# A change to a kernel

A Trainium2 kernel in Tile for eight cores. Each change is traced through the code before it is run; then its result is given, and at the end why.

## The inputs

From the reference program:

~~~python
D_MODEL = 1024
BATCH = 1
SEQ = 1024
DEPTH = 1
MEM_TOKENS = 256
N_MEM_HEADS = 4
DH_MEM = 128
MEM_WIDTH = N_MEM_HEADS * DH_MEM
N_DIFF_HEADS = 8
DH_DIFF = 64
DIFF_Q_WIDTH = N_DIFF_HEADS * 2 * DH_DIFF
DIFF_V_WIDTH = N_DIFF_HEADS * 2 * DH_DIFF
Q_BLOCK = 128
POOL_WINDOWS = (2, 4, 8, 16)
POOL_GROUPS = len(POOL_WINDOWS)
POOL_GROUP_WIDTH = 128
POOL_WIDTH = POOL_GROUPS * POOL_GROUP_WIDTH
N_BRANCHES = 3
IN_COLS = 2 * DIFF_Q_WIDTH + DIFF_V_WIDTH + POOL_WIDTH + MEM_WIDTH + N_BRANCHES * D_MODEL
D_FF = 2816
CONV_WIDTH = 3
NORM_EPS = 1e-6
kernel_name = "hybrid_diffattn_pool_memxattn_convffn"
_drawn_inputs = setup_float32
def setup_float32(seed: int = 0) -> dict:
    key = jax.random.key(0)
    ks = jax.random.split(key, 24)
    def nrm(k, shape, scale):
        return jax.random.normal(k, shape, jnp.float32) * scale
    def gain(k, n):
        return 1.0 + nrm(k, (DEPTH, n), 0.05)
    return {
        "x": nrm(ks[0], (BATCH, SEQ, D_MODEL), 1.0),
        "mem": nrm(ks[1], (BATCH, MEM_TOKENS, D_MODEL), 1.0),
        "norm_mix_pre": gain(ks[2], D_MODEL),
        "w_in": nrm(ks[3], (DEPTH, D_MODEL, IN_COLS), D_MODEL ** -0.5),
        "lambda_q1": nrm(ks[4], (DEPTH, DH_DIFF), 0.1),
        "lambda_k1": nrm(ks[5], (DEPTH, DH_DIFF), 0.1),
        "lambda_q2": nrm(ks[6], (DEPTH, DH_DIFF), 0.1),
        "lambda_k2": nrm(ks[7], (DEPTH, DH_DIFF), 0.1),
        "subln_g": gain(ks[8], 2 * DH_DIFF),
        "w_attn_branch": nrm(ks[9], (DEPTH, DIFF_V_WIDTH, D_MODEL), DIFF_V_WIDTH ** -0.5),
        "pool_w": nrm(ks[10], (DEPTH, POOL_GROUPS, POOL_GROUP_WIDTH, POOL_GROUP_WIDTH), POOL_GROUP_WIDTH ** -0.5),
        "pool_scale": gain(ks[11], POOL_WIDTH),
        "w_pool_branch": nrm(ks[12], (DEPTH, POOL_WIDTH, D_MODEL), POOL_WIDTH ** -0.5),
        "norm_mem": gain(ks[13], D_MODEL),
        "w_mem_kv": nrm(ks[14], (DEPTH, D_MODEL, 2 * MEM_WIDTH), D_MODEL ** -0.5),
        "w_mem_branch": nrm(ks[15], (DEPTH, MEM_WIDTH, D_MODEL), MEM_WIDTH ** -0.5),
        "w_out": nrm(ks[16], (DEPTH, D_MODEL, D_MODEL), D_MODEL ** -0.5),
        "norm_mix_post": gain(ks[17], D_MODEL),
        "norm_ffn_pre": gain(ks[18], D_MODEL),
        "w_up": nrm(ks[19], (DEPTH, D_MODEL, 2 * D_FF), D_MODEL ** -0.5),
        "conv_w": nrm(ks[20], (DEPTH, CONV_WIDTH, 2 * D_FF), CONV_WIDTH ** -0.5),
        "conv_b": nrm(ks[21], (DEPTH, 2 * D_FF), 0.02),
        "w_down": nrm(ks[22], (DEPTH, D_FF, D_MODEL), D_FF ** -0.5),
        "norm_ffn_post": gain(ks[23], D_MODEL),
    }
def setup_float32(seed=0):
    import zlib
    import numpy as np
    out = dict(_drawn_inputs(seed))
    spreads = {}
    factors = {'lambda_k1': 17.188,
     'lambda_q2': 20.771,
     'norm_mem': 8.0,
     'conv_b': 3.316,
     'subln_g': 8.0,
     'pool_scale': 8.0}
    for name, (base, spread) in spreads.items():
        noise = np.random.default_rng([zlib.crc32(name.encode()), seed]).standard_normal(out[name].shape)
        drawn = base * np.exp(spread * noise) if base else spread * noise
        out[name] = __import__('jax').numpy.asarray(drawn.astype(out[name].dtype))
    for name, factor in factors.items():
        out[name] = (out[name] * factor).astype(out[name].dtype)
    return out
def setup_inputs():
    return {k: jnp.asarray(v).astype(jnp.bfloat16) for k, v in setup_float32(0).items()}
~~~

## The kernel

This version passes the check below. Parts that the changes do not touch are left out, as marked.

~~~python
from concourse import bass, mybir
from concourse.masks import make_identity
BF = mybir.dt.bfloat16
F32 = mybir.dt.float32
ALU = mybir.AluOpType
ACTF = mybir.ActivationFunctionType
AX = mybir.AxisListType
S, D, EPS = 1024, 1024, 1e-6
KB = D // 128
PAD = 18
WIN = 146
HW = 130
SLOT = 196
DFF = 2816
NEG = -1.0e30
def input_shard_spec():
    return {}
def kernel(tc, ins, outs):
    nc = tc.nc
    pid = nc.partition_id()
    groups = [list(range(8))]
    DEP = mybir.DependencyInfo(mybir.DependencyClass.Sync, mybir.DependencyReason.DATA)
    ORD = mybir.DependencyInfo(mybir.DependencyClass.NoSync, mybir.DependencyReason.DATA)
    def after(b, a, info=DEP):
        tc.add_manual_dep(b.ins, a.ins.name, info, reason="kernel order")
# ... lines 26 to 34 left out
    V, A, G, T, SY = nc.vector, nc.scalar, nc.gpsimd, nc.tensor, nc.sync
    from contextlib import ExitStack
    with ExitStack() as st:
        cst = st.enter_context(tc.tile_pool(name="cst", bufs=1))
        wts = st.enter_context(tc.tile_pool(name="wts", bufs=9))
        sm = st.enter_context(tc.tile_pool(name="sm", bufs=4))
        psg = st.enter_context(tc.tile_pool(name="psg", bufs=2, space=bass.MemoryType.PSUM))
        psf = st.enter_context(tc.tile_pool(name="psf", bufs=1, space=bass.MemoryType.PSUM))
        psh = st.enter_context(tc.tile_pool(name="psh", bufs=1, space=bass.MemoryType.PSUM))
        p1 = ExitStack()
        ph1 = p1.enter_context(tc.tile_pool(name="ph1", bufs=1))
        pe = ExitStack()
        xst = pe.enter_context(tc.tile_pool(name="xst", bufs=1))
        wmk = ph1.tile([128, 2, KB, 128], BF, name="wmk")
        wmq = ph1.tile([128, KB, 128], BF, name="wmq")
        hGm = ph1.tile([128, 8, KB, 32], BF, name="hGm")
        memT = ph1.tile([128, KB, 256], BF, name="memT")
        qT = ph1.tile([128, S], BF, name="qT")
        kT = ph1.tile([128, S], BF, name="kT")
        v = ph1.tile([128, 8, 128], BF, name="v")
        bias = ph1.tile([128, 1024], F32, name="bias")
        ob = ph1.tile([128, 8, 128], BF, name="ob")
        kTm = ph1.tile([128, 256], BF, name="kTm")
        vm = ph1.tile([128, 2, 128], BF, name="vm")
        qTm = ph1.tile([128, 512], BF, name="qTm")
        Pm = ph1.tile([128, 4, 256], BF, name="Pm")
        PTm = ph1.tile([128, 2, 512], BF, name="PTm")
        wu_p = ph1.tile([128, KB, 512], BF, name="wu_p")
        hw = ph1.tile([128, KB, WIN], BF, name="hw")
        u = ph1.tile([128, 4, WIN], F32, name="u")
        cnt = ph1.tile([128, 32], F32, name="cnt")
        cnt0 = ph1.tile([128, 32], F32, name="cnt0")
        ic = ph1.tile([128, 4, HW], F32, name="ic")
        ic0 = ph1.tile([128, 4, 32], F32, name="ic0")
        pp = ph1.tile([128, 4, HW], BF, name="pp")
        wsum = [ph1.tile([128, 4, WIN], F32, name=f"ws{g}") for g in range(2)]
        ptm = ph1.tile([128, HW], F32, name="ptm")
        snd = ph1.tile([128, 8, SLOT], BF, name="snd")
        wg = ph1.tile([128, KB, 384], BF, name="wg")
        hG = [ph1.tile([128, 8, 4, 128], BF, name=f"hG{p}") for p in range(2)]
        snd2 = ph1.tile([128, 8, 3, HW], BF, name="snd2")
        mh = pid // 2
        half = pid % 2
        xo = cst.tile([128, D], BF, name="xo")
        SY.dma_start(out=xo[:], in_=x[bass.ds(pid * 128, 128), :])
        xm = cst.tile([64, D], BF, name="xm")
        gcA = cst.tile([16, 128], BF, name="gcA")
        V.memset(xm[:], 0.0)
        A.dma_start(out=gcA[0:8, :], in_=ins["norm_mix_pre"][0, :].rearrange("(b p) -> b p", p=128))
        A.dma_start(out=gcA[8:16, :], in_=ins["norm_mem"][0, :].rearrange("(b p) -> b p", p=128))
        SY.dma_start(out=xm[0:PAD, :], in_=x[bass.ds((pid * 128 + 1024 - PAD) % 1024, PAD), :])
        SY.dma_start(out=xm[32:64, :], in_=ins["mem"][0, bass.ds(pid * 32, 32), :])
        ident = cst.tile([128, 128], BF, name="ident")
        make_identity(nc, ident[:])
        mhalf = cst.tile([128, 1], F32, name="mhalf")
        G.memset(mhalf[:], -0.5)
        i8 = cst.tile([128, 8], F32, name="i8")
        G.iota(i8[:], pattern=[[1, 8]], base=0, channel_multiplier=0, allow_small_or_imprecise_dtypes=True)
        epst = cst.tile([128, 1], F32, name="epst")
        V.memset(epst[:], EPS)
        warm = sm.tile([128, 1], F32, name="warm")
        A.activation(warm[:], epst[:], ACTF.Exp)
        wqkv = xst.tile([128, 3, KB, 128], BF, name="wqkv")
        for j in range(3):
            SY.dma_start(out=wqkv[:, j], in_=w_in[:, :, bass.ds(pid * 128 + j * 1024, 128)])
        def rstd_col(ss, scale, name, eps=EPS):
            if eps is not None:
                a = sm.tile([128, 1], F32, name=name + "_a", tag="rs_a")
                G.tensor_scalar(a[:], ss, scale, eps, op0=ALU.mult, op1=ALU.add)
                ss = a[:]
            b = sm.tile([128, 1], F32, name=name + "_b", tag="rs_b")
            G.tensor_tensor(b[:], ss, mhalf[:], op=ALU.pow)
            return b
        hmask = cst.tile([128, 1], F32, name="hmask")
        V.tensor_scalar(hmask[:], i8[:, bass.ds(pid, 1)], 1.0, None, op0=ALU.min)
        gcp = cst.tile([128, 16], F32, name="gcp")
        tp = psh.tile([128, 1024], BF, name="tpva", tag="h")
        T.transpose(tp[:, 0:16], gcA[:], ident[0:16, 0:16])
        A.copy(gcp[:], tp[:, 0:16])
        jk = xn = xst.tile([128, D], BF, name="xn")
        ssa = sm.tile([128, 2], F32, name="ssa")
# ... lines 116 to 118 left out
        var = sm.tile([128, 1], F32, name="var")
        V.scalar_tensor_tensor(var[:], ssa[:, 0:1], 1.0 / D, ssa[:, 1:2], op0=ALU.mult, op1=ALU.add)
        rso = sm.tile([128, 1], F32, name="rso")
        G.tensor_tensor(rso[:], var[:], mhalf[:], op=ALU.pow)
        V.tensor_scalar(xn[:], xo[:], rso[:], None, op0=ALU.mult)
        tpx = psg.tile([128, KB, 128], BF, name="tpx", tag="g")
        for k in range(KB):
            T.transpose(tpx[:, k], xn[:, k * 128:(k + 1) * 128], ident[:])
        gx = gcp[:, 0:8].unsqueeze(2)
        gm = gcp[:, 8:16].unsqueeze(2)
        hs = [xst.tile([128, 4, 128], BF, name=f"hs{p}") for p in range(2)]
        hm_s = xst.tile([128, KB, 32], BF, name="hm_s")
        V.tensor_tensor(hs[0][:], tpx[:, 0:4], gx[:, 0:4].broadcast_to([128, 4, 128]), op=ALU.mult)
        for k in range(4, 8):
            last = A.activation(hs[1][:, k - 4], tpx[:, k], ACTF.Copy, scale=gcp[:, k:k + 1])
        ssm = sm.tile([64, 1], F32, name="ssm")
        jm = xmn = xst.tile([64, D], BF, name="xmn")
        z = V.tensor_tensor_reduce(jm[:], xm[:], xm[:], 1.0 / D, EPS, op0=ALU.mult, op1=ALU.add, accum_out=ssm[:])
        after(z, last)
        rsm = sm.tile([64, 1], F32, name="rsm")
        G.tensor_tensor(rsm[:], ssm[:], mhalf[0:64, :], op=ALU.pow)
        V.tensor_scalar(rsm[0:32, :], rsm[0:32, :], hmask[0:32, :], None, op0=ALU.mult)
        V.tensor_scalar(xmn[:], xm[:], rsm[:], None, op0=ALU.mult)
        tpm = psg.tile([128, KB, 64], BF, name="tpm", tag="g")
        for k in range(KB):
            T.transpose(tpm[:, k], xmn[:, k * 128:(k + 1) * 128], ident[0:64, 0:64])
        V.tensor_tensor(hm_s[:], tpm[:, :, 32:64], gm.broadcast_to([128, KB, 32]), op=ALU.mult)
        with tc.collective(replica_groups=groups, shared_outs=[hG[0][:], hG[1][:], hGm[:]], sems=3) as cc:
            for p, (dst, src) in enumerate(((hG[0], hs[0]), (hG[1], hs[1]), (hGm, hm_s))):
                cc.remote_dma_broadcast_einops(dst[:].rearrange("p r k t -> p r (k t)"), src[:].rearrange("p k t -> p (k t)"),
                                               remote_sem=cc.sems[p], repeat="R p f -> S p R f")
            for p, dst in enumerate((hG[0], hG[1], hGm)):
                cc.wait_inc(cc.sems[p], 16, acquire=[dst[:]])
            trig = cc.triggers[1]
        V.tensor_tensor(hw[:, :, 0:PAD], tpm[:, :, 0:PAD], gx.broadcast_to([128, KB, PAD]), op=ALU.mult)
        for p in range(2):
            V.tensor_copy(hw[:, 4 * p:4 * p + 4, PAD:WIN], hs[p][:])
        bulk = []
        def load(out, in_, first=None, cuts=1):
            n = out.shape[1]
            for c in range(cuts):
                a, b = n * c // cuts, n * (c + 1) // cuts
                d = SY.dma_start(out=out[:, a:b], in_=in_[:, a:b])
                if first is not None and c == 0:
                    after(d, first)
                if len(bulk) >= 4:
                    after(d, bulk[-4])
                bulk.append(d)
# ... lines 167 to 170 left out
        lamv = cst.tile([128, 4, 64], BF, name="lamv")
        for j, nm in enumerate(("lambda_q1", "lambda_k1", "lambda_q2", "lambda_k2")):
            after(SY.dma_start(out=lamv[:, j], in_=ins[nm][0:1, :].broadcast_to([128, 64])), trig)
        gcol = cst.tile([128, 128], BF, name="gcol")
        z = G.memset(gcol[:], 0.0)
        after(z, last)
        rows = {}
        r = 0
        for nm, src, n in (
            ("subln", ins["subln_g"][0, :], 1),
            ("mix_post", ins["norm_mix_post"][0, :], 8),
            ("ffn_pre", ins["norm_ffn_pre"][0, :], 8),
            ("pool_scale", ins["pool_scale"][0, :], 4),
            ("conv_b", ins["conv_b"][0, :], 44),
# ... lines 185 to 189 left out
        pw = cst.tile([128, 4, 128], BF, name="pw")
        load(pw[:], ins["pool_w"][0, :, :, :].rearrange("g c d -> c g d"))
        cwr = cst.tile([44, 3, 128], BF, name="cwr")
        after(SY.dma_start(out=cwr[:], in_=ins["conv_w"][0, :, :].rearrange("j (b p) -> b j p", p=128)), trig)
        rcv = cst.tile([128, 8, SLOT], BF, name="rcv")
        rcv2 = cst.tile([128, 24, HW], BF, name="rcv2")
        rcv2v = rcv2[:].rearrange("p (r j) f -> p r j f", r=8)
        slt = cst.tile([128, 8], F32, name="slt")
# ... lines 198 to 200 left out
        sl = cst.tile([128, 1], F32, name="sl")
# ... lines 202 to 210 left out
        ones = cst.tile([128, 128], BF, name="ones")
# ... lines 212 to 214 left out
        ps_s = pss.enter_context(tc.tile_pool(name="pss", bufs=2, space=bass.MemoryType.PSUM))
        pqk = [ps_s.tile([128, 1024], F32, name=f"pqk{j}", tag="S") for j in range(2)]
        for p in range(2):
            for j in range(2):
                for kk in range(4):
                    for hh in range(2):
                        T.matmul(pqk[j][:, hh * 512:(hh + 1) * 512].rearrange("p (r t) -> p r t", r=4),
                                 lhsT=wqkv[:, j, 4 * p + kk, :], rhs=hG[p][:, 4 * hh:4 * hh + 4, kk],
                                 start=(p == 0 and kk == 0), stop=(p == 1 and kk == 3))
        A.activation(qT[:], pqk[0][:], ACTF.Copy, scale=0.125)
        V.tensor_copy(kT[:], pqk[1][:])
        for grp in (1, 0):
            ps = psg.tile([128, 4, 128], F32, name=f"psv{grp}", tag="g")
            for i in range(4):
                for k in range(KB):
                    T.matmul(ps[:, i, :], lhsT=hG[k // 4][:, grp * 4 + i, k % 4], rhs=wqkv[:, 2, k, :],
                             start=(k == 0), stop=(k == KB - 1))
            if grp:
                A.copy(v[:, grp * 4:(grp + 1) * 4, :], ps[:])
            else:
                vev = V.tensor_copy(v[:, grp * 4:(grp + 1) * 4, :], ps[:])
        lj = xst.tile([128, 64], F32, name="lj")
        ls = cst.tile([128, 2], F32, name="ls")
# ... lines 238 to 240 left out
        le = cst.tile([128, 2], F32, name="le")
        A.activation(le[:], ls[:], ACTF.Exp)
        nlam = cst.tile([128, 1], F32, name="nlam")
        V.scalar_tensor_tensor(nlam[:], le[:, 1:2], -0.2, le[:, 0:1], op0=ALU.add, op1=ALU.subtract)
        gc = cst.tile([128, 128], F32, name="gc")
        tp = psh.tile([128, 1024], BF, name="tpv", tag="h")
        z = T.transpose(tp[:, 0:128], gcol[:], ident[:])
        after(z, vev)
        V.tensor_copy(gc[:], tp[:, 0:128])
        def col(nm, b):
            return gc[:, rows[nm] + b:rows[nm] + b + 1]
        def cols(nm, b0, b1, w):
            return gc[:, rows[nm] + b0:rows[nm] + b1].unsqueeze(2).broadcast_to([128, b1 - b0, w])
        sub8 = cst.tile([128, 1], F32, name="sub8")
# ... lines 255 to 257 left out
        att = pss.enter_context(tc.tile_pool(name="att", bufs=2, reuse_waits="tile"))
        oss = sm.tile([128, 8], F32, name="oss")
        Pt, Lt = {}, {}
        def scores(i):
            W = 128 * (i + 1)
            l = sm.tile([128, 2], F32, name=f"l{i}", tag="l")
            Ps, Ss = [], []
            for c in range(2):
                Ss.append(ps_s.tile([128, 1024], F32, name=f"S{i}{c}", tag="S"))
            for a in range(0, W, 512):
                b = min(W, a + 512)
                for c in range(2):
                    T.matmul(Ss[c][:, a:b], lhsT=qT[c * 64:(c + 1) * 64, i * 128:(i + 1) * 128],
                             rhs=kT[c * 64:(c + 1) * 64, a:b], start=True, stop=True)
            for c in range(2):
                t = att.tile([128, 1024], F32, name=f"t{i}{c}", tag="t")
                nm = sm.tile([128, 1], F32, name=f"nm{i}{c}", tag="nm")
                V.tensor_tensor_reduce(t[:, 0:W], Ss[c][:, 0:W], bias[:, 896 - 128 * i:1024], -1.0, 3.0e38,
                                       op0=ALU.add, op1=ALU.min, accum_out=nm[:])
                P = att.tile([128, 1024], BF, name=f"P{i}{c}", tag=f"P{c}")
                A.activation(P[:, 0:W], t[:, 0:W], ACTF.Exp, bias=nm[:], scale=-1.0, accum_out=l[:, c:c + 1])
                Ps.append(P)
            Pt[i], Lt[i] = Ps, l
        def values(i):
            Ps, l = Pt[i], Lt[i]
            rc = sm.tile([128, 2], F32, name=f"rc{i}", tag="rc")
            V.reciprocal(rc[:], l[:])
            dg = att.tile([128, 2, 128], BF, name=f"dg{i}", tag="dg")
            V.tensor_scalar(dg[:, 0], ident[:], rc[:, 0:1], None, op0=ALU.mult)
            V.tensor_scalar(dg[:, 1], ident[:], rc[:, 1:2], nlam[:], op0=ALU.mult, op1=ALU.mult)
            AT = att.tile([128, 8, 128], BF, name=f"AT{i}", tag="AT")
            for q0 in range(0, i + 1, 4):
                q1 = min(i + 1, q0 + 4)
                ps = psg.tile([128, 4, 128], F32, name=f"psat{i}{q0}", tag="g")
                for kb in range(q0, q1):
                    T.matmul(ps[:, kb - q0], lhsT=Ps[0][:, kb * 128:(kb + 1) * 128], rhs=dg[:, 0], start=True, stop=False)
                    T.matmul(ps[:, kb - q0], lhsT=Ps[1][:, kb * 128:(kb + 1) * 128], rhs=dg[:, 1], start=False, stop=True)
                if i % 2 == 0 or q0:
                    A.copy(AT[:, q0:q1], ps[:, 0:q1 - q0])
                else:
                    V.tensor_copy(AT[:, q0:q1], ps[:, 0:q1 - q0])
            o = psg.tile([128, 512], F32, name=f"o{i}", tag="g")
            for kb in range(i + 1):
                T.matmul(o[:, 0:128], lhsT=AT[:, kb], rhs=v[:, kb], start=(kb == 0), stop=(kb == i))
            A.copy(ob[:, i], o[:, 0:128])
            jk = sm.tile([128, 128], BF, name=f"ajk{i}", tag="ajk", bufs=2)
            V.tensor_tensor_reduce(jk[:], ob[:, i], ob[:, i], 1.0 / 128, EPS, op0=ALU.mult, op1=ALU.add, accum_out=oss[:, i:i + 1])
        def finish(a, b):
            n = b - a
            rs = sm.tile([128, 8], F32, name=f"ors{a}")
            G.tensor_tensor(rs[:, a:b], oss[:, a:b], mhalf[:].broadcast_to([128, n]), op=ALU.pow)
            V.tensor_tensor(ob[:, a:b], ob[:, a:b], rs[:, a:b].unsqueeze(2).broadcast_to([128, n, 128]), op=ALU.mult)
            tp = psh.tile([128, 8, 128], BF, name=f"tpa{a}", tag="h")
            for i in range(a, b):
                T.transpose(tp[:, i - a], ob[:, i], ident[:])
            A.activation(snd[:, a:b, 2:HW], tp[:, 0:n], ACTF.Copy, scale=sub8[:])
            c = min(b, 7)
            V.tensor_copy(snd[:, a + 1:c + 1, 0:2], snd[:, a:c, 128:130])
        def gate(j):
            for hh in range(2):
                ps = psf.tile([128, 4, 128], F32, name=f"psg{j}{hh}", tag="f")
                for k in range(KB):
                    T.matmul(ps[:], lhsT=wg[:, k, j * 128:(j + 1) * 128], rhs=hG[k // 4][:, 4 * hh:4 * hh + 4, k % 4],
                             start=(k == 0), stop=(k == KB - 1))
                tanh = A.activation(snd2[:, 4 * hh:4 * hh + 4, j, 2:HW], ps[:], ACTF.Tanh, scale=0.5)
            V.tensor_copy(snd2[:, 1:8, j, 0:2], snd2[:, 0:7, j, 128:130])
            return tanh
# ... lines 325 to 331 left out
        ps = psh.tile([128, 2, 256], F32, name="pskm", tag="h")
# ... lines 333 to 340 left out
        ps = psh.tile([128, 512], F32, name="psqm", tag="h")
        for k in range(KB):
            T.matmul(ps[:].rearrange("p (r j) -> p r j", r=8), lhsT=wmq[:, k, :], rhs=hG[k // 4][:, :, k % 4, bass.ds(half * 64, 64)], start=(k == 0), stop=(k == KB - 1))
        A.activation(qTm[:], ps[:], ACTF.Copy, scale=128.0 ** -0.5)
        scores(3)
        values(4)
        nmm = sm.tile([128, 4], F32, name="nmm")
        lm = sm.tile([128, 4], F32, name="lm")
        for tpr in range(2):
            ps = psh.tile([128, 2, 256], F32, name=f"pssm{tpr}", tag="h")
# ... lines 351 to 357 left out
        rlm = sm.tile([128, 4], F32, name="rlm")
# ... lines 359 to 366 left out
        tp = psh.tile([128, 2, 512], BF, name="tppm", tag="h")
# ... lines 368 to 371 left out
        ps = psh.tile([128, 512], F32, name="psom", tag="h")
# ... lines 373 to 381 left out
        with tc.collective(replica_groups=groups, shared_outs=[rcv[:]], sems=1) as cc:
            cc.remote_dma_broadcast_einops(rcv[:], snd[:], remote_sem=cc.sems[0], rearrange="R p S f -> S p R f")
            cc.wait_inc(cc.sems[0], 16, acquire=[rcv[:]])
        gate(0)
        gate(1)
        pid128 = sm.tile([128, 1], F32, name="pid128")
# ... lines 388 to 396 left out
        for gp in range(2):
            ps = psf.tile([128, 2, 256], F32, name=f"psu{gp}", tag="f")
# ... lines 399 to 413 left out
        yp = cst.tile([128, 4, HW], BF, name="yp")
        for g in range(4):
            ps = psh.tile([128, 512], F32, name=f"psyp{g}", tag="h")
# ... lines 417 to 419 left out
        with tc.collective(replica_groups=groups, shared_outs=[rcv2[:]], sems=1) as cc:
            cc.remote_dma_broadcast_einops(rcv2[:].rearrange("p (r j) f -> p r (j f)", r=8), snd2[:].rearrange("p s j f -> p s (j f)"),
                                           remote_sem=cc.sems[0], rearrange="R p S f -> S p R f")
            cc.wait_inc(cc.sems[0], 16, acquire=[rcv2[:]])
        pss.close()
        p1.close()
        psi = st.enter_context(tc.tile_pool(name="psi", bufs=4, space=bass.MemoryType.PSUM))
        pha = st.enter_context(tc.tile_pool(name="pha", bufs=1, reuse_waits="tile"))
        wtb = st.enter_context(tc.tile_pool(name="wtb", bufs=7, reuse_waits="tile"))
        ph2 = st.enter_context(tc.tile_pool(name="ph2", bufs=1, reuse_waits="tile"))
        def wtile(name, shape, early):
            return (wts if early else wtb).tile(shape, BF, name=name, tag="w")
# ... lines 432 to 439 left out
        gpost = ph2.tile([128, D], BF, name="gpost")
# ... lines 441 to 443 left out
        wup = []
# ... lines 445 to 449 left out
        SY.dma_start(out=gpost[:], in_=ins["norm_ffn_post"][0:1, :].broadcast_to([128, D]))
# ... lines 451 to 456 left out
        cw = cst.tile([128, 3, 44], F32, name="cw")
        tp2 = psg.tile([128, 3, 64], BF, name="tpc", tag="g")
# ... lines 459 to 461 left out
        xT = pha.tile([128, KB, HW], F32, name="xT", tag="xT")
        tp = psg.tile([128, KB, 128], BF, name="tpxo", tag="g")
# ... lines 464 to 466 left out
        tph = psg.tile([128, KB, 32], BF, name="tpxh", tag="g")
        for k in range(KB):
            T.transpose(tph[:, k], xm[0:32, k * 128:(k + 1) * 128], ident[0:32, 0:32])
        V.tensor_scalar(xT[:, :, 0:2], tph[:, :, 16:18], hmask[:], None, op0=ALU.mult)
        xTb = pha.tile([128, KB, HW], BF, name="xTb")
        G.tensor_copy(xTb[:], xT[:])
        sx = pha.tile([128, KB, HW], BF, name="sx")
        G.tensor_tensor(sx[:], xT[:], xT[:], op=ALU.mult)
        xg = pha.tile([128, KB, HW], BF, name="xg")
        G.tensor_tensor(xg[:], xT[:], cols("ffn_pre", 0, KB, HW), op=ALU.mult)
        gh = cst.tile([128, KB], F32, name="gh")
        G.tensor_scalar(gh[:], gc[:, rows["mix_post"]:rows["mix_post"] + 8], 0.5, None, op0=ALU.mult)
        gf = cst.tile([128, KB], F32, name="gf")
        G.tensor_tensor(gf[:], gh[:], gc[:, rows["ffn_pre"]:rows["ffn_pre"] + 8], op=ALU.mult)
        twos = cst.tile([128, 128], BF, name="twos")
        G.memset(twos[:], 2.0)
        om = pha.tile([128, 4, HW], BF, name="om")
# ... lines 484 to 487 left out
        mix = ph2.tile([128, KB, HW], BF, name="mix")
        tgv = rcv2[:].rearrange("p (b d) f -> p d b f", b=3)
        for d in range(KB):
            ps = psi.tile([128, 3, HW], F32, name=f"psb{d}", tag="i")
# ... lines 492 to 498 left out
            m3 = ph2.tile([128, 3, HW], BF, name=f"m3{d}", tag="m3", bufs=3)
            V.scalar_tensor_tensor(m3[:], tgv[:, d], 1.0, ps[:], op0=ALU.add, op1=ALU.mult)
            ma = ph2.tile([128, HW], BF, name=f"ma{d}", tag="ma", bufs=3)
            V.tensor_tensor(ma[:], m3[:, 0], m3[:, 1], op=ALU.add)
            V.tensor_tensor(mix[:, d], ma[:], m3[:, 2], op=ALU.add)
        yg = ph2.tile([128, KB, HW], BF, name="yg")
        sy = ph2.tile([128, KB, HW], BF, name="sy", tag="sy")
        sxy = ph2.tile([128, KB, HW], BF, name="sxy", tag="sxy")
        syy = ph2.tile([128, KB, HW], BF, name="syy", tag="sq")
        s_y = psg.tile([128, HW], F32, name="s_y", tag="g")
        s_x = psg.tile([128, HW], F32, name="s_x", tag="g")
        for k in range(KB):
            T.matmul(s_x[:], lhsT=ones[:], rhs=sx[:, k], start=(k == 0), stop=(k == KB - 1))
        mx = ph2.tile([128, HW], F32, name="mx")
# ... lines 513 to 515 left out
        s_xy = psh.tile([128, HW], F32, name="s_xy", tag="h")
        s_yy = psf.tile([128, HW], F32, name="s_yy", tag="f")
        yf = ph2.tile([128, KB, HW], BF, name="yf")
        for d0, d1 in ((0, 3), (3, 6), (6, 7), (7, 8)):
            ps = psi.tile([128, 3, HW], F32, name=f"pso{d0}", tag="i")
            for d in range(d0, d1):
                for k in range(KB):
                    T.matmul(ps[:, d - d0], lhsT=wo[d // 4][:, k, (d % 4) * 128:(d % 4 + 1) * 128], rhs=mix[:, k],
                             start=(k == 0), stop=(k == KB - 1))
            z = A.activation(sy[:, d0:d1], ps[:, 0:d1 - d0], ACTF.Square, scale=0.5)
            after(z, table, ORD)
            V.tensor_tensor(yg[:, d0:d1], ps[:, 0:d1 - d0], gh[:, d0:d1].unsqueeze(2).broadcast_to([128, d1 - d0, HW]), op=ALU.mult)
            V.tensor_tensor(sxy[:, d0:d1], yg[:, d0:d1], xTb[:, d0:d1], op=ALU.mult)
            V.tensor_tensor(syy[:, d0:d1], yg[:, d0:d1], yg[:, d0:d1], op=ALU.mult)
            for d in range(d0, d1):
                A.activation(yf[:, d], ps[:, d - d0], ACTF.Copy, scale=gf[:, d:d + 1])
            for dst, sq, w in ((s_y, sy, ones), (s_xy, sxy, twos), (s_yy, syy, ones)):
                for d in range(d0, d1):
                    T.matmul(dst[:], lhsT=w[:], rhs=sq[:, d], start=(d == 0), stop=(d == 7))
        def rsqrt_mean(s, nm):
            lv = ph2.tile([128, HW], F32, name=nm + "l")
            a = A.activation(lv[:], s, ACTF.Ln, scale=1.0 / D, bias=epst[:])
            after(a, table, ORD)
            r = ph2.tile([128, HW], F32, name=nm)
            A.activation(r[:], lv[:], ACTF.Exp, scale=-0.5)
            return r, lv
        r1, l1 = rsqrt_mean(s_y[:], "r1")
        r1h = ph2.tile([128, HW], BF, name="r1h")
        A.activation(r1h[:], l1[:], ACTF.Exp, scale=-0.5)
        q1 = ph2.tile([128, HW], F32, name="q1")
# ... lines 546 to 548 left out
        q4i = V.tensor_tensor(q1[:], q1[:], mx[:], op=ALU.add)
        l2 = q1
        A.activation(l2[:], q1[:], ACTF.Ln, scale=1.0 / D, bias=epst[:])
        r2 = ph2.tile([128, HW], BF, name="r2")
# ... lines 553 to 555 left out
        h2 = ph2.tile([128, KB, HW], BF, name="h2")
        def bc(r, n):
            return r[:].unsqueeze(1).broadcast_to([128, n, HW])
        for e in range(2):
            E = G if e else V
            z = E.tensor_tensor(yf[:, 4 * e:4 * e + 4], yf[:, 4 * e:4 * e + 4], bc(r1h, 4), op=ALU.mult)
            if e == 0:
                after(z, q4i, ORD)
            pool_last = E.tensor_tensor(yf[:, 4 * e:4 * e + 4], yf[:, 4 * e:4 * e + 4], xg[:, 4 * e:4 * e + 4], op=ALU.add)
        for e in range(2):
            h2i = V.tensor_tensor(h2[:, 4 * e:4 * e + 4], yf[:, 4 * e:4 * e + 4], bc(r2, 4), op=ALU.mult)
        x1 = ph2.tile([128, KB, HW], F32, name="x1", tag="x1")
        z = G.tensor_tensor(x1[:], yg[:], bc(r1, KB), op=ALU.mult)
        after(z, pool_last, ORD)
        G.tensor_tensor(x1[:], x1[:], xT[:], op=ALU.add)
        act = ph2.tile([128, 22, 128], BF, name="act")
        def up_mm(blk, ps, k0, k1, js=(0, 1)):
            for j in js:
                for k in range(k0, k1):
                    mm = T.matmul(ps[:, j], lhsT=wup[blk // 2][:, k, j, (blk % 2) * 128:(blk % 2 + 1) * 128], rhs=h2[:, k],
                                  start=(k == 0), stop=(k == KB - 1))
            return mm
        for c in range(11):
            for tt in range(2):
                blk = c * 2 + tt
                if blk == 0 or blk > 3:
                    ps = psi.tile([128, 2, HW], F32, name=f"psf{blk}", tag="i")
                if blk == 0:
                    first = [ps] + [psi.tile([128, 2, HW], F32, name=f"psf{b}", tag="i") for b in range(1, 4)]
                    for k0 in (0, 4):
                        for b in range(4):
                            up_mm(b, first[b], k0, k0 + 4, (0,))
                    for b in range(4):
                        up_mm(b, first[b], 0, KB, (1,))
                elif blk < 4:
                    ps = first[blk]
                else:
                    mm = up_mm(blk, ps, 0, KB)
                    if blk == 8:
                        up8 = mm
                res = []
                for j in range(2):
                    bi = j * 22 + blk
                    t0 = ph2.tile([128, 128], F32, name=f"c0{blk}{j}", tag=f"c0{j}", bufs=3)
                    z = A.activation(t0[:], ps[:, j, 0:128], ACTF.Identity, scale=cw[:, 0, bi:bi + 1], bias=col("conv_b", bi))
                    after(z, table2, ORD)
                    t1 = ph2.tile([128, 128], F32, name=f"c1{blk}{j}", tag=f"c1{j}", bufs=3)
                    V.scalar_tensor_tensor(t1[:], ps[:, j, 1:129], cw[:, 1, bi:bi + 1], t0[:], op0=ALU.mult, op1=ALU.add)
                    t2 = ph2.tile([128, 128], BF, name=f"c2{blk}{j}", tag=f"c2{j}", bufs=4)
                    V.scalar_tensor_tensor(t2[:], ps[:, j, 2:130], cw[:, 2, bi:bi + 1], t1[:], op0=ALU.mult, op1=ALU.add)
                    res.append(t2)
                ge = ph2.tile([128, 128], BF, name=f"ge{blk}", tag="ge", bufs=3)
                A.activation(ge[:], res[0][:], ACTF.Gelu_apprx_tanh)
                G.tensor_tensor(act[:, blk], ge[:], res[1][:], op=ALU.mult)
        x1b = ph2.tile([128, KB, HW], BF, name="x1b", tag="sy")
        G.tensor_copy(x1b[:, :, 0:128], x1[:, :, 2:HW])
        tp = psg.tile([128, KB, 128], BF, name="tpr", tag="g")
        for k in range(KB):
            after(T.transpose(tp[:, k], x1b[:, k, 0:128], ident[:]), up8, ORD)
        x1t = ph2.tile([128, D], BF, name="x1t")
        A.copy(x1t[:], tp[:].rearrange("p k t -> p (k t)"))
        mine = ph2.tile([128, KB * HW], BF, name="mine", tag="sxy")
        ff = pha.tile([128, KB * HW], F32, name="ff", tag="xT")
        ss2 = sm.tile([128, 2], F32, name="ss2")
        pd = [psg.tile([128, 512], F32, name=f"psd{j}", tag="g") for j in range(2)]
# ... lines 621 to 623 left out
        for j in range(2):
            jk = ph2.tile([128, 512], BF, name=f"fjk{j}", tag="fjk", bufs=1)
            A.activation(jk[:], pd[j][:], ACTF.Square, accum_out=ss2[:, j:j + 1])
            V.tensor_tensor(ff[:, j * 512:(j + 1) * 512], pd[j][:], gpost[:, j * 512:(j + 1) * 512], op=ALU.mult)
        sst = sm.tile([128, 1], F32, name="sst")
        G.tensor_tensor(sst[:], ss2[:, 0:1], ss2[:, 1:2], op=ALU.add)
        rf = rstd_col(sst[:], 1.0 / D, "f")
        for j in range(2):
            V.scalar_tensor_tensor(mine[:, j * 512:(j + 1) * 512], ff[:, j * 512:(j + 1) * 512], rf[:],
                                   x1t[:, j * 512:(j + 1) * 512], op0=ALU.mult, op1=ALU.add)
        every = [wtb.tile([128, 8, 512], BF, name=f"every{j}", tag="w") for j in range(2)]
        with tc.collective(replica_groups=groups, shared_outs=[e[:] for e in every], sems=2) as cc:
            for j in range(2):
                cc.remote_dma_broadcast_einops(every[j][:], mine[:, j * 512:(j + 1) * 512], remote_sem=cc.sems[j], repeat="R p f -> S p R f")
            for j in range(2):
                cc.wait_inc(cc.sems[j], 16, acquire=[every[j][:]])
        ov = outs[0][0, :, :].rearrange("(r p) f -> p r f", p=128)
        for j in range(2):
            SY.dma_start(out=ov[:, :, j * 512:(j + 1) * 512], in_=every[j][:])
~~~

## The check

Each version is built for the chip and then run in the instruction-level simulator with its race detector on. The run must end, and the outputs must be finite and agree with the reference within bounds. A version can fail by a data race, a semaphore race, a deadlock, NaN or inf, wrong values, a read of memory that it has not written, or a refusal by the build. The simulator fills memory that was never written with NaN and refuses most reads of bytes that still belong to an earlier tile. Tile gives a tile its slot at its first write; tiles of one tag take their slots in the order in which the code first writes them, while other ready work may be reordered; a deadlock over slots is found when the kernel is built.

## Change 1, to the kernel above

~~~diff
--- before.py
+++ after.py
@@ -1,4 +1,7 @@
 from concourse import bass, mybir
+from concourse.kernels.custom_comms.operand import DstId, remote_transfer
+from concourse.libnrt import (TRN2_NUM_CORES_PER_NODE, PhysicalAddress, get_dma_mask_from_physical,
+                              logical_to_physical_core_id)
 from concourse.masks import make_identity
 BF = mybir.dt.bfloat16
 F32 = mybir.dt.float32
@@ -71,7 +74,7 @@
         ptm = ph1.tile([128, HW], F32, name="ptm")
         snd = ph1.tile([128, 8, SLOT], BF, name="snd")
         wg = ph1.tile([128, KB, 384], BF, name="wg")
-        hG = [ph1.tile([128, 8, 4, 128], BF, name=f"hG{p}") for p in range(2)]
+        hG = [ph1.tile([128, 8, 2, 128], BF, name=f"hG{p}") for p in range(4)]
         snd2 = ph1.tile([128, 8, 3, HW], BF, name="snd2")
         mh = pid // 2
         half = pid % 2
@@ -120,17 +123,19 @@
         V.scalar_tensor_tensor(var[:], ssa[:, 0:1], 1.0 / D, ssa[:, 1:2], op0=ALU.mult, op1=ALU.add)
         rso = sm.tile([128, 1], F32, name="rso")
         G.tensor_tensor(rso[:], var[:], mhalf[:], op=ALU.pow)
-        V.tensor_scalar(xn[:], xo[:], rso[:], None, op0=ALU.mult)
-        tpx = psg.tile([128, KB, 128], BF, name="tpx", tag="g")
-        for k in range(KB):
-            T.transpose(tpx[:, k], xn[:, k * 128:(k + 1) * 128], ident[:])
+        dro = xst.tile([128, 128], BF, name="dro")
+        V.tensor_scalar(dro[:], ident[:], rso[:], None, op0=ALU.mult)
+        tpx = [psg.tile([128, 4, 128], F32, name=f"tpx{p}", tag="g") for p in range(2)]
+        for k in range(KB):
+            T.matmul(tpx[k // 4][:, k % 2], lhsT=xo[:, k * 128:(k + 1) * 128], rhs=dro[:], start=True, stop=True)
         gx = gcp[:, 0:8].unsqueeze(2)
         gm = gcp[:, 8:16].unsqueeze(2)
-        hs = [xst.tile([128, 4, 128], BF, name=f"hs{p}") for p in range(2)]
+        hs = [xst.tile([128, 2, 128], BF, name=f"hs{p}") for p in range(4)]
         hm_s = xst.tile([128, KB, 32], BF, name="hm_s")
-        V.tensor_tensor(hs[0][:], tpx[:, 0:4], gx[:, 0:4].broadcast_to([128, 4, 128]), op=ALU.mult)
-        for k in range(4, 8):
-            last = A.activation(hs[1][:, k - 4], tpx[:, k], ACTF.Copy, scale=gcp[:, k:k + 1])
+        for p in (0, 2):
+            V.tensor_tensor(hs[p][:], tpx[p // 2][:, 0:2], gx[:, 2 * p:2 * p + 2].broadcast_to([128, 2, 128]), op=ALU.mult)
+            for k in (2, 3):
+                last = A.activation(hs[p + 1][:, k - 2], tpx[p // 2][:, k], ACTF.Copy, scale=gcp[:, 2 * p + k:2 * p + k + 1])
         ssm = sm.tile([64, 1], F32, name="ssm")
         jm = xmn = xst.tile([64, D], BF, name="xmn")
         z = V.tensor_tensor_reduce(jm[:], xm[:], xm[:], 1.0 / D, EPS, op0=ALU.mult, op1=ALU.add, accum_out=ssm[:])
@@ -139,20 +144,21 @@
         G.tensor_tensor(rsm[:], ssm[:], mhalf[0:64, :], op=ALU.pow)
         V.tensor_scalar(rsm[0:32, :], rsm[0:32, :], hmask[0:32, :], None, op0=ALU.mult)
         V.tensor_scalar(xmn[:], xm[:], rsm[:], None, op0=ALU.mult)
-        tpm = psg.tile([128, KB, 64], BF, name="tpm", tag="g")
+        tpm = psh.tile([128, KB, 64], BF, name="tpm", tag="h")
         for k in range(KB):
             T.transpose(tpm[:, k], xmn[:, k * 128:(k + 1) * 128], ident[0:64, 0:64])
         V.tensor_tensor(hm_s[:], tpm[:, :, 32:64], gm.broadcast_to([128, KB, 32]), op=ALU.mult)
-        with tc.collective(replica_groups=groups, shared_outs=[hG[0][:], hG[1][:], hGm[:]], sems=3) as cc:
-            for p, (dst, src) in enumerate(((hG[0], hs[0]), (hG[1], hs[1]), (hGm, hm_s))):
+        with tc.collective(replica_groups=groups, shared_outs=[t[:] for t in hG] + [hGm[:]], sems=5) as cc:
+            pairs = list(zip(hG + [hGm], hs + [hm_s]))
+            for p, (dst, src) in enumerate(pairs):
                 cc.remote_dma_broadcast_einops(dst[:].rearrange("p r k t -> p r (k t)"), src[:].rearrange("p k t -> p (k t)"),
                                                remote_sem=cc.sems[p], repeat="R p f -> S p R f")
-            for p, dst in enumerate((hG[0], hG[1], hGm)):
+            for p, (dst, src) in enumerate(pairs):
                 cc.wait_inc(cc.sems[p], 16, acquire=[dst[:]])
-            trig = cc.triggers[1]
+            trig = cc.triggers[3]
         V.tensor_tensor(hw[:, :, 0:PAD], tpm[:, :, 0:PAD], gx.broadcast_to([128, KB, PAD]), op=ALU.mult)
-        for p in range(2):
-            V.tensor_copy(hw[:, 4 * p:4 * p + 4, PAD:WIN], hs[p][:])
+        for p in range(4):
+            V.tensor_copy(hw[:, 2 * p:2 * p + 2, PAD:WIN], hs[p][:])
         bulk = []
         def load(out, in_, first=None, cuts=1):
             n = out.shape[1]
@@ -214,20 +220,20 @@
         pss = ExitStack()
         ps_s = pss.enter_context(tc.tile_pool(name="pss", bufs=2, space=bass.MemoryType.PSUM))
         pqk = [ps_s.tile([128, 1024], F32, name=f"pqk{j}", tag="S") for j in range(2)]
-        for p in range(2):
+        for p in range(4):
             for j in range(2):
-                for kk in range(4):
+                for kk in range(2):
                     for hh in range(2):
                         T.matmul(pqk[j][:, hh * 512:(hh + 1) * 512].rearrange("p (r t) -> p r t", r=4),
-                                 lhsT=wqkv[:, j, 4 * p + kk, :], rhs=hG[p][:, 4 * hh:4 * hh + 4, kk],
-                                 start=(p == 0 and kk == 0), stop=(p == 1 and kk == 3))
+                                 lhsT=wqkv[:, j, 2 * p + kk, :], rhs=hG[p][:, 4 * hh:4 * hh + 4, kk],
+                                 start=(p == 0 and kk == 0), stop=(p == 3 and kk == 1))
         A.activation(qT[:], pqk[0][:], ACTF.Copy, scale=0.125)
         V.tensor_copy(kT[:], pqk[1][:])
         for grp in (1, 0):
             ps = psg.tile([128, 4, 128], F32, name=f"psv{grp}", tag="g")
             for i in range(4):
                 for k in range(KB):
-                    T.matmul(ps[:, i, :], lhsT=hG[k // 4][:, grp * 4 + i, k % 4], rhs=wqkv[:, 2, k, :],
+                    T.matmul(ps[:, i, :], lhsT=hG[k // 2][:, grp * 4 + i, k % 2], rhs=wqkv[:, 2, k, :],
                              start=(k == 0), stop=(k == KB - 1))
             if grp:
                 A.copy(v[:, grp * 4:(grp + 1) * 4, :], ps[:])
@@ -317,7 +323,7 @@
             for hh in range(2):
                 ps = psf.tile([128, 4, 128], F32, name=f"psg{j}{hh}", tag="f")
                 for k in range(KB):
-                    T.matmul(ps[:], lhsT=wg[:, k, j * 128:(j + 1) * 128], rhs=hG[k // 4][:, 4 * hh:4 * hh + 4, k % 4],
+                    T.matmul(ps[:], lhsT=wg[:, k, j * 128:(j + 1) * 128], rhs=hG[k // 2][:, 4 * hh:4 * hh + 4, k % 2],
                              start=(k == 0), stop=(k == KB - 1))
                 tanh = A.activation(snd2[:, 4 * hh:4 * hh + 4, j, 2:HW], ps[:], ACTF.Tanh, scale=0.5)
             V.tensor_copy(snd2[:, 1:8, j, 0:2], snd2[:, 0:7, j, 128:130])
@@ -340,7 +346,7 @@
         V.tensor_copy(vm[:], ps[:, 1].rearrange("p (m d) -> p m d", m=2))
         ps = psh.tile([128, 512], F32, name="psqm", tag="h")
         for k in range(KB):
-            T.matmul(ps[:].rearrange("p (r j) -> p r j", r=8), lhsT=wmq[:, k, :], rhs=hG[k // 4][:, :, k % 4, bass.ds(half * 64, 64)], start=(k == 0), stop=(k == KB - 1))
+            T.matmul(ps[:].rearrange("p (r j) -> p r j", r=8), lhsT=wmq[:, k, :], rhs=hG[k // 2][:, :, k % 2, bass.ds(half * 64, 64)], start=(k == 0), stop=(k == KB - 1))
         A.activation(qTm[:], ps[:], ACTF.Copy, scale=128.0 ** -0.5)
         scores(3)
         values(4)
@@ -469,15 +475,14 @@
             T.transpose(tph[:, k], xm[0:32, k * 128:(k + 1) * 128], ident[0:32, 0:32])
         V.tensor_scalar(xT[:, :, 0:2], tph[:, :, 16:18], hmask[:], None, op0=ALU.mult)
         xTb = pha.tile([128, KB, HW], BF, name="xTb")
-        G.tensor_copy(xTb[:], xT[:])
+        A.copy(xTb[:], xT[:])
         sx = pha.tile([128, KB, HW], BF, name="sx")
-        G.tensor_tensor(sx[:], xT[:], xT[:], op=ALU.mult)
+        A.activation(sx[:], xT[:], ACTF.Square)
         xg = pha.tile([128, KB, HW], BF, name="xg")
         G.tensor_tensor(xg[:], xT[:], cols("ffn_pre", 0, KB, HW), op=ALU.mult)
-        gh = cst.tile([128, KB], F32, name="gh")
-        G.tensor_scalar(gh[:], gc[:, rows["mix_post"]:rows["mix_post"] + 8], 0.5, None, op0=ALU.mult)
+        gp = gc[:, rows["mix_post"]:rows["mix_post"] + 8]
         gf = cst.tile([128, KB], F32, name="gf")
-        G.tensor_tensor(gf[:], gh[:], gc[:, rows["ffn_pre"]:rows["ffn_pre"] + 8], op=ALU.mult)
+        G.tensor_tensor(gf[:], gp, gc[:, rows["ffn_pre"]:rows["ffn_pre"] + 8], op=ALU.mult)
         twos = cst.tile([128, 128], BF, name="twos")
         G.memset(twos[:], 2.0)
         om = pha.tile([128, 4, HW], BF, name="om")
@@ -499,8 +504,9 @@
             m3 = ph2.tile([128, 3, HW], BF, name=f"m3{d}", tag="m3", bufs=3)
             V.scalar_tensor_tensor(m3[:], tgv[:, d], 1.0, ps[:], op0=ALU.add, op1=ALU.mult)
             ma = ph2.tile([128, HW], BF, name=f"ma{d}", tag="ma", bufs=3)
-            V.tensor_tensor(ma[:], m3[:, 0], m3[:, 1], op=ALU.add)
-            V.tensor_tensor(mix[:, d], ma[:], m3[:, 2], op=ALU.add)
+            E = V if d == 7 else G
+            E.tensor_tensor(ma[:], m3[:, 0], m3[:, 1], op=ALU.add)
+            E.tensor_tensor(mix[:, d], ma[:], m3[:, 2], op=ALU.add)
         yg = ph2.tile([128, KB, HW], BF, name="yg")
         sy = ph2.tile([128, KB, HW], BF, name="sy", tag="sy")
         sxy = ph2.tile([128, KB, HW], BF, name="sxy", tag="sxy")
@@ -515,20 +521,23 @@
         after(table, z, ORD)
         s_xy = psh.tile([128, HW], F32, name="s_xy", tag="h")
         s_yy = psf.tile([128, HW], F32, name="s_yy", tag="f")
-        yf = ph2.tile([128, KB, HW], BF, name="yf")
+        yf = [ph2.tile([128, 4, HW], BF, name=f"yf{e}") for e in range(2)]
         for d0, d1 in ((0, 3), (3, 6), (6, 7), (7, 8)):
             ps = psi.tile([128, 3, HW], F32, name=f"pso{d0}", tag="i")
             for d in range(d0, d1):
                 for k in range(KB):
                     T.matmul(ps[:, d - d0], lhsT=wo[d // 4][:, k, (d % 4) * 128:(d % 4 + 1) * 128], rhs=mix[:, k],
                              start=(k == 0), stop=(k == KB - 1))
-            z = A.activation(sy[:, d0:d1], ps[:, 0:d1 - d0], ACTF.Square, scale=0.5)
+            yb = ph2.tile([128, 3, HW], BF, name=f"yb{d0}", tag="yb", bufs=3)
+            n = d1 - d0
+            z = A.activation(yb[:, 0:n], ps[:, 0:n], ACTF.Copy, scale=0.5)
             after(z, table, ORD)
-            V.tensor_tensor(yg[:, d0:d1], ps[:, 0:d1 - d0], gh[:, d0:d1].unsqueeze(2).broadcast_to([128, d1 - d0, HW]), op=ALU.mult)
+            A.activation(sy[:, d0:d1], yb[:, 0:n], ACTF.Square)
+            V.tensor_tensor(yg[:, d0:d1], yb[:, 0:n], gp[:, d0:d1].unsqueeze(2).broadcast_to([128, n, HW]), op=ALU.mult)
             V.tensor_tensor(sxy[:, d0:d1], yg[:, d0:d1], xTb[:, d0:d1], op=ALU.mult)
             V.tensor_tensor(syy[:, d0:d1], yg[:, d0:d1], yg[:, d0:d1], op=ALU.mult)
             for d in range(d0, d1):
-                A.activation(yf[:, d], ps[:, d - d0], ACTF.Copy, scale=gf[:, d:d + 1])
+                A.activation(yf[d // 4][:, d % 4], yb[:, d - d0], ACTF.Copy, scale=gf[:, d:d + 1])
             for dst, sq, w in ((s_y, sy, ones), (s_xy, sxy, twos), (s_yy, syy, ones)):
                 for d in range(d0, d1):
                     T.matmul(dst[:], lhsT=w[:], rhs=sq[:, d], start=(d == 0), stop=(d == 7))
@@ -557,52 +566,45 @@
         def bc(r, n):
             return r[:].unsqueeze(1).broadcast_to([128, n, HW])
         for e in range(2):
-            E = G if e else V
-            z = E.tensor_tensor(yf[:, 4 * e:4 * e + 4], yf[:, 4 * e:4 * e + 4], bc(r1h, 4), op=ALU.mult)
-            if e == 0:
-                after(z, q4i, ORD)
-            pool_last = E.tensor_tensor(yf[:, 4 * e:4 * e + 4], yf[:, 4 * e:4 * e + 4], xg[:, 4 * e:4 * e + 4], op=ALU.add)
-        for e in range(2):
-            h2i = V.tensor_tensor(h2[:, 4 * e:4 * e + 4], yf[:, 4 * e:4 * e + 4], bc(r2, 4), op=ALU.mult)
+            z = V.tensor_tensor(yf[e][:], yf[e][:], bc(r1h, 4), op=ALU.mult)
+            after(z, q4i if e == 0 else h2i, ORD)
+            V.tensor_tensor(yf[e][:], yf[e][:], xg[:, 4 * e:4 * e + 4], op=ALU.add)
+            h2i = V.tensor_tensor(h2[:, 4 * e:4 * e + 4], yf[e][:], bc(r2, 4), op=ALU.mult)
         x1 = ph2.tile([128, KB, HW], F32, name="x1", tag="x1")
         z = G.tensor_tensor(x1[:], yg[:], bc(r1, KB), op=ALU.mult)
-        after(z, pool_last, ORD)
         G.tensor_tensor(x1[:], x1[:], xT[:], op=ALU.add)
         act = ph2.tile([128, 22, 128], BF, name="act")
-        def up_mm(blk, ps, k0, k1, js=(0, 1)):
-            for j in js:
-                for k in range(k0, k1):
-                    mm = T.matmul(ps[:, j], lhsT=wup[blk // 2][:, k, j, (blk % 2) * 128:(blk % 2 + 1) * 128], rhs=h2[:, k],
-                                  start=(k == 0), stop=(k == KB - 1))
+        def up_mm(blk, ps, j, k0, k1):
+            for k in range(k0, k1):
+                mm = T.matmul(ps, lhsT=wup[blk // 2][:, k, j, (blk % 2) * 128:(blk % 2 + 1) * 128], rhs=h2[:, k],
+                              start=(k == 0), stop=(k == KB - 1))
             return mm
+        early = [psi.tile([128, 2, HW], F32, name=f"psf_{b}", tag="i") for b in range(4)]
+        for k0 in (0, 4):
+            for b in range(4):
+                up_mm(b // 2, early[b][:, 0], b % 2, k0, k0 + 4)
         for c in range(11):
             for tt in range(2):
                 blk = c * 2 + tt
-                if blk == 0 or blk > 3:
+                if blk < 2:
+                    pj = [early[blk * 2 + j][:, 0] for j in range(2)]
+                else:
                     ps = psi.tile([128, 2, HW], F32, name=f"psf{blk}", tag="i")
-                if blk == 0:
-                    first = [ps] + [psi.tile([128, 2, HW], F32, name=f"psf{b}", tag="i") for b in range(1, 4)]
-                    for k0 in (0, 4):
-                        for b in range(4):
-                            up_mm(b, first[b], k0, k0 + 4, (0,))
-                    for b in range(4):
-                        up_mm(b, first[b], 0, KB, (1,))
-                elif blk < 4:
-                    ps = first[blk]
-                else:
-                    mm = up_mm(blk, ps, 0, KB)
+                    pj = [ps[:, j] for j in range(2)]
+                    for j in range(2):
+                        mm = up_mm(blk, pj[j], j, 0, KB)
                     if blk == 8:
                         up8 = mm
                 res = []
                 for j in range(2):
                     bi = j * 22 + blk
                     t0 = ph2.tile([128, 128], F32, name=f"c0{blk}{j}", tag=f"c0{j}", bufs=3)
-                    z = A.activation(t0[:], ps[:, j, 0:128], ACTF.Identity, scale=cw[:, 0, bi:bi + 1], bias=col("conv_b", bi))
+                    z = A.activation(t0[:], pj[j][:, 0:128], ACTF.Identity, scale=cw[:, 0, bi:bi + 1], bias=col("conv_b", bi))
                     after(z, table2, ORD)
                     t1 = ph2.tile([128, 128], F32, name=f"c1{blk}{j}", tag=f"c1{j}", bufs=3)
-                    V.scalar_tensor_tensor(t1[:], ps[:, j, 1:129], cw[:, 1, bi:bi + 1], t0[:], op0=ALU.mult, op1=ALU.add)
+                    V.scalar_tensor_tensor(t1[:], pj[j][:, 1:129], cw[:, 1, bi:bi + 1], t0[:], op0=ALU.mult, op1=ALU.add)
                     t2 = ph2.tile([128, 128], BF, name=f"c2{blk}{j}", tag=f"c2{j}", bufs=4)
-                    V.scalar_tensor_tensor(t2[:], ps[:, j, 2:130], cw[:, 2, bi:bi + 1], t1[:], op0=ALU.mult, op1=ALU.add)
+                    V.scalar_tensor_tensor(t2[:], pj[j][:, 2:130], cw[:, 2, bi:bi + 1], t1[:], op0=ALU.mult, op1=ALU.add)
                     res.append(t2)
                 ge = ph2.tile([128, 128], BF, name=f"ge{blk}", tag="ge", bufs=3)
                 A.activation(ge[:], res[0][:], ACTF.Gelu_apprx_tanh)
@@ -622,21 +624,31 @@
             for j in range(2):
                 T.matmul(pd[j][:], lhsT=act[:, k], rhs=wdn[k // 4][:, k % 4, j * 512:(j + 1) * 512], start=(k == 0), stop=(k == 21))
         for j in range(2):
+            V.tensor_tensor(ff[:, j * 512:(j + 1) * 512], pd[j][:], gpost[:, j * 512:(j + 1) * 512], op=ALU.mult)
             jk = ph2.tile([128, 512], BF, name=f"fjk{j}", tag="fjk", bufs=1)
-            A.activation(jk[:], pd[j][:], ACTF.Square, accum_out=ss2[:, j:j + 1])
-            V.tensor_tensor(ff[:, j * 512:(j + 1) * 512], pd[j][:], gpost[:, j * 512:(j + 1) * 512], op=ALU.mult)
+            A.activation(jk[:], pd[1 - j][:], ACTF.Square, scale=1.0 / 32, accum_out=ss2[:, j:j + 1])
         sst = sm.tile([128, 1], F32, name="sst")
-        G.tensor_tensor(sst[:], ss2[:, 0:1], ss2[:, 1:2], op=ALU.add)
-        rf = rstd_col(sst[:], 1.0 / D, "f")
+        V.scalar_tensor_tensor(sst[:], ss2[:, 0:1], EPS, ss2[:, 1:2], op0=ALU.add, op1=ALU.add)
+        rf = rstd_col(sst[:], None, "f", eps=None)
+        every = [wtb.tile([128, 8, 512], BF, name=f"every{j}", tag="w") for j in range(2)]
         for j in range(2):
             V.scalar_tensor_tensor(mine[:, j * 512:(j + 1) * 512], ff[:, j * 512:(j + 1) * 512], rf[:],
                                    x1t[:, j * 512:(j + 1) * 512], op0=ALU.mult, op1=ALU.add)
-        every = [wtb.tile([128, 8, 512], BF, name=f"every{j}", tag="w") for j in range(2)]
         with tc.collective(replica_groups=groups, shared_outs=[e[:] for e in every], sems=2) as cc:
-            for j in range(2):
-                cc.remote_dma_broadcast_einops(every[j][:], mine[:, j * 512:(j + 1) * 512], remote_sem=cc.sems[j], repeat="R p f -> S p R f")
-            for j in range(2):
-                cc.wait_inc(cc.sems[j], 16, acquire=[every[j][:]])
+            for arm in tc.SwitchCoreId([mybir.EngineType.Pool], n=2 * TRN2_NUM_CORES_PER_NODE):
+                me = arm.logical % 8
+                here = logical_to_physical_core_id(arm.logical, arm.node_id_4 & 1, trn_type="TRN2")
+                to = logical_to_physical_core_id(arm.logical - me, arm.node_id_4 & 1, trn_type="TRN2")
+                free = get_dma_mask_from_physical(here, to)
+                mask = sum(1 << e for e in [e for e in range(16) if free >> e & 1][:8])
+                pa = PhysicalAddress.from_phys(to)
+                for j in range(2):
+                    cc.remote_dma_fused([remote_transfer(
+                        dst_ids=[DstId(rid=pa.rid, pnc=pa.pnc)], dma_engine_mask=mask, remote_sem=cc.sems[j].sem,
+                        src=mine[:, j * 512:(j + 1) * 512], dst=every[j][:, me])])
+                if me == 0:
+                    for j in range(2):
+                        cc.wait_inc(cc.sems[j], 64, acquire=[every[j][:]])
         ov = outs[0][0, :, :].rearrange("(r p) f -> p r f", p=128)
         for j in range(2):
             SY.dma_start(out=ov[:, :, j * 512:(j + 1) * 512], in_=every[j][:])
~~~

### Trace

1. Hunks in order.
 - Imports: `DstId`, `remote_transfer`, and core-id helpers.
 - `hG`: two `[128, 8, 4, 128]` tiles become four `[128, 8, 2, 128]`.
 - Front end: `xn` and the transposes become `dro` and matmuls into two F32 tiles `tpx[p]`, tag "g". `hs` becomes four tiles.
 - `tpm` moves from `psg`/"g" to `psh`/"h". The first collective goes from 3 to 5 semaphores, `trig` to `triggers[3]`, and `hw` copies in four pieces.
 - q/k, v, gate and memory-q matmuls get new `hG` indices.
 - `xTb` and `sx` move to ScalarE. `gh` becomes `gp`, and `ma`/`mix` move to GpSimd except d = 7.
 - `yb` is new (tag "yb", bufs 3) and `yf` is split in two. The h2 chain is on VectorE.
 - Up projection: `early` and per-j `pj`.
 - Tail: sum of squares scaled by 1/32, `every` made earlier, and the broadcast replaced by a send to one core.

2. `hG` bytes. Before: 2 x 8*4*128*2 = 16384 per partition. After: 4 x 8*2*128*2 = 16384. There is no growth. `dro` adds 256 bytes, and `hs` keeps 2048 in total.

3. PSUM size of `tpx`. `[128, 4, 128]` F32 is 2048 bytes, one bank. Two tiles take the two "g" slots. Pools total 2 (g) + 1 (f) + 1 (h) + 4 (pss: two slots of 1024 F32) = 8 banks. `tpm` is 8*64*2 = 1024 bytes, so it fits the "h" slot after `tpva`. Space closes.

4. Matmul operands. `lhsT=xo[:, k*128:(k+1)*128]` is tokens by features, and `rhs=dro` is a diagonal of `rso`. The product is features by tokens, scaled per token, which is the wanted transpose. Both are bf16, the output is F32 in PSUM with N = 128. `xo` comes from the DMA and `dro` from VectorE in the line above. Operands are legal.

5. Where do the products land? The line is `T.matmul(tpx[k // 4][:, k % 2], ...)`, with each tile having four sub-blocks. By hand:
 - k=0: `tpx[0][:, 0]`
 - k=1: `tpx[0][:, 1]`
 - k=2: `tpx[0][:, 0]` again
 - k=3: `tpx[0][:, 1]` again
 - k=4: `tpx[1][:, 0]`
 - k=7: `tpx[1][:, 1]`

 Each has `start=True`, so k=2 overwrites k=0. The Trainium skill's PSUM page says a first matmul overwrites the data of its output and clears only bits elsewhere in the bank, so sub-blocks 2 and 3 get no data from any of the eight matmuls.

6. Are sub-blocks 2 and 3 read? For p = 0: `for k in (2, 3): ... A.activation(hs[p + 1][:, k - 2], tpx[p // 2][:, k], ACTF.Copy, ...)` reads `tpx[0][:, 2]` and `tpx[0][:, 3]`. For p = 2 it reads `tpx[1][:, 2]` and `tpx[1][:, 3]`. No printed line writes any of these four. They are F32 elements 256 to 511 of each bank.

7. Could an earlier tile have left finite bytes there? Printed users of "g" before `tpx`: none. `tpva` is in `psh`. Lines 116 to 118 are left out, but even a tile there would leave another tile's bytes, and those cannot be written under the name `tpx`. Either way it is a read of bytes this tile never wrote. The finding holds on every schedule.

8. The written half is wrong too. `tpx[0][:, 0:2]` holds k=2 and k=3 while the gain `gx[:, 0:2]` is for k=0 and 1. That would be wrong values, but only behind the read of step 6.

9. First collective. Five pairs are zipped, `cc.sems[0..4]` are each waited to 16 with acquire on their own `dst`. `triggers[3]` is the fourth trigger if each broadcast makes one. It closes on the printed lines.

10. `hG` consumers. q/k: p in 0..3, kk in 0..1, weight index 2p+kk from 0 to 7; start at (0,0), stop at (3,1). v, gate and `psqm`: `hG[k // 2][..., k % 2]`, with k=7 giving `hG[3]`, 1. All agree. `hw[:, 2p:2p+2]` also covers 0 to 7.

11. GpSimd `ma` and `mix`. Operands `m3`, `ma`, `mix` are SBUF, so the rule that GpSimd cannot touch PSUM is kept. `A.copy(xTb)` and `Square` read SBUF `xT`. Legal.

12. Scaling of `yb`: it is 0.5*ps. `sy = yb²` equals the former `Square` with scale 0.5. `yg = yb*gp` equals ps*0.5*gain, and `gf` without 0.5 times `yb` agrees with the old product. `yf[d // 4][:, d % 4]` covers d = 3 in tile 0 and d = 5 as tile 1, block 1. Closes.

13. h2 chain: for e=1, `after(z, h2i, ORD)` uses the h2i set at e=0. The last h2i is the e=1 one. Whether left-out lines use `gh` or `pool_last` cannot be seen.

14. Up projection. `early[b]` with b=0..3 holds (blk 0, j 0), (0, 1), (1, 0), (1, 1); `pj = early[blk*2+j]` matches. Four "i" slots are held and then reused from blk 2 as blk 0 and 1 drain. Each early bank holds one group at a time: k0=0 starts, k0=4 continues. blk 8 still sets `up8`. Closes.

15. Tail sum. (1/32)² = 1/1024, the mean over D. EPS is added once, and `rstd_col` with eps None takes `sst` straight. `pd[1 - j]` covers both halves. Closes.

16. Final collective. Each core sends with 8 engines to slot `me` of one core; 8 senders x 8 engines = 64, equal to the wait. Only `me == 0` waits. On the other seven cores the output DMA still reads `every[j]`, which no one sends to them. Whether those outputs count cannot be settled from the printed lines; if refused, it is again a read of unwritten memory, and later in time.

17. Weighing. The first fault met, on every schedule and every core, is the ScalarE read of `tpx[0][:, 2]`, whose block the `k % 2` index never fills. Should the read be let through, NaN would flow into `hs[1]` and `hs[3]` and out through the q/k matmuls; the cause is still the unwritten read. The forecast is a failure by a read of memory never written, with NaN as the lesser alternative.

Verdict before the run: it reads memory that it has not written, or goes out of bounds (chance of passing: 2 in 100).

### Result

The version read memory that it had not written, or went out of bounds.

~~~text
concourse.bass_interp.WorkerFailure: Worker process crashed during simulation: 1 (exit code 1), 2 (exit code 1), 3 (exit code 1), 4 (exit code 1), 5 (exit code 1), 6 (exit code 1), 7 (exit code 1), 8 (exit code 1)
Worker 1 raised RuntimeError: Attempt to read data for psum tensor tpx0_199 (id: 2) accessed memory that's uninitialized
(The other workers' errors are in this exception's `raised`, and on stderr.)
~~~

## Trying a fix

Step 5 found this fault: tpx0_199 in the message is `tpx[0]`, whose sub-blocks 2 and 3 the index `k % 2` never fills. The matmul needs `k % 4`, which supplies four blocks per tile; the readers already expect that layout, so only the writer changes.

~~~diff
--- before.py
+++ after.py
@@ -128,5 +128,5 @@
         tpx = [psg.tile([128, 4, 128], F32, name=f"tpx{p}", tag="g") for p in range(2)]
         for k in range(KB):
-            T.matmul(tpx[k // 4][:, k % 2], lhsT=xo[:, k * 128:(k + 1) * 128], rhs=dro[:], start=True, stop=True)
+            T.matmul(tpx[k // 4][:, k % 4], lhsT=xo[:, k * 128:(k + 1) * 128], rhs=dro[:], start=True, stop=True)
         gx = gcp[:, 0:8].unsqueeze(2)
         gm = gcp[:, 8:16].unsqueeze(2)
~~~

The eight products now fill all four 128-column blocks of both `tpx` tiles, and each block meets its own gain. Sizes and counts do not change. The risk is a fault hidden later: seven cores copy out an `every` that receives no data, which passes only if their reads are allowed and their outputs do not count. The 64 increments on the receiving core agree with its wait, so a pass is likely. Chance of passing: 86 in 100.

The patched version read memory that it had not written, or went out of bounds.

~~~text
concourse.bass_interp.WorkerFailure: Worker process crashed during simulation: 3 (exit code 1)
Worker 3 raised RuntimeError: Attempt to read data for sbuf tensor every0_2306 (id: 404) accessed memory that's potentially conflicting with
- wup3_1070 (line 437, id: 183)
~~~

### A second try, on top of the first

The run shows that the first fault is gone: the kernel gets past `tpx`, and another fault that it hid now shows. The message names a read of `every0`, which conflicts with `wup3`, an earlier weight tile. Step 16 had left this open. Every arm's `dst=every[j][:, me]` goes to the core of `arm.logical - me`, so one core of eight receives. The join pads the other seven counts to 64 but moves no data. Their output DMA still reads `every[j]`, whose bytes still belong to the weight tile. A repair must give each reader all eight slices. Guarding the output DMA would leave seven outputs unwritten, and nothing printed says that they may be. The send to a single core is therefore the fault, and the broadcast returns with its count of 16.

~~~diff
--- before.py
+++ after.py
@@ -636,18 +636,8 @@
                                    x1t[:, j * 512:(j + 1) * 512], op0=ALU.mult, op1=ALU.add)
         with tc.collective(replica_groups=groups, shared_outs=[e[:] for e in every], sems=2) as cc:
-            for arm in tc.SwitchCoreId([mybir.EngineType.Pool], n=2 * TRN2_NUM_CORES_PER_NODE):
-                me = arm.logical % 8
-                here = logical_to_physical_core_id(arm.logical, arm.node_id_4 & 1, trn_type="TRN2")
-                to = logical_to_physical_core_id(arm.logical - me, arm.node_id_4 & 1, trn_type="TRN2")
-                free = get_dma_mask_from_physical(here, to)
-                mask = sum(1 << e for e in [e for e in range(16) if free >> e & 1][:8])
-                pa = PhysicalAddress.from_phys(to)
-                for j in range(2):
-                    cc.remote_dma_fused([remote_transfer(
-                        dst_ids=[DstId(rid=pa.rid, pnc=pa.pnc)], dma_engine_mask=mask, remote_sem=cc.sems[j].sem,
-                        src=mine[:, j * 512:(j + 1) * 512], dst=every[j][:, me])])
-                if me == 0:
-                    for j in range(2):
-                        cc.wait_inc(cc.sems[j], 64, acquire=[every[j][:]])
+            for j in range(2):
+                cc.remote_dma_broadcast_einops(every[j][:], mine[:, j * 512:(j + 1) * 512], remote_sem=cc.sems[j], repeat="R p f -> S p R f")
+            for j in range(2):
+                cc.wait_inc(cc.sems[j], 16, acquire=[every[j][:]])
         ov = outs[0][0, :, :].rearrange("(r p) f -> p r f", p=128)
         for j in range(2):
~~~

Each of eight senders adds 2 to every receiver's semaphore, 16 in all, so each core's output DMA waits for and then reads its own eight slices. These lines passed in the version before the change, and `every` keeps its tag and size. What remains is a wrong value or a race in the other hunks that the crashes hid; by the trace's steps 9 to 15 they close, so a pass is likely. Chance of passing: 87 in 100.

The patched version passed the check.

The pass confirms that both reads now find data; it was not run on a chip. The patch cures the second fault but gives up the send to one core, and the core-id imports stand unused. "The send to a single core is therefore the fault" is too strong: the fault is that send together with a store on every core. The store inside the arm with `me == 0` would be the other place to mend, but only if the outputs of the other seven cores do not count, which no printed line settles.

## Why change 1 failed

The check refuses most reads of PSUM or SBUF bytes that the tile has not received, these two among them; the statement of the check and both messages show it. Before the change `tpx[:, k]` filled all eight blocks, and the closing broadcast gave every core all eight slices.

For the second fault the rule is that a wait orders a read but brings no data. A count padded at the join lets a core's store go ahead even when nobody has sent to that core, so every core that reads a slice must be one to which that slice is sent.

A chip would be harmed by the first fault: the Trainium skill's PSUM page says that nothing resets the data within a process, so stale contents (zeros in a fresh process's first kernel) would enter `hs[1]` and `hs[3]`, and `hs[0]` and `hs[2]` would carry the wrong features. By the second, seven cores would store whatever their slots still held.

The trace in hindsight. The forecast of the trace was right, decided by steps 5 and 6. Step 16 is false in "Only `me == 0` waits": `cc.wait_inc` only declares a count, and a read after the join waits for the largest count over the arms, 64, on every core. Its product 8 x 8 = 64 matches the printed constant, but one count per engine was assumed, and the patched version no longer uses it. The doubt that step 16 raised about seven cores proved to be the second fault: the first try's run refused the read because the bytes still belonged to an earlier tile. That try's forecast named this risk and still gave 86 in 100.

Step 7 names left-out lines but rightly does not depend on them. Step 9 assumed one trigger per broadcast. Step 12's equalities hold only before rounding, since `yb` is now rounded to bf16 first; the patched version keeps this and stays within the bounds. The patched version also settles step 13's doubt about unseen uses of `gh` or `pool_last`, because it builds without either name.

To carry over. When a tile is split into several tiles, run every index quotient and modulus by hand and set the blocks written beside the blocks each later instruction reads. When a broadcast becomes a send to fewer cores, list the cores that receive beside the cores that read.
